# A change to a kernel

A Trainium2 kernel in Tile. Each change is traced through the code before it is run; then its result is given, and at the end why.

## The inputs

From the reference program:

~~~python
D_MODEL = 1024
BATCH = 1
SEQ = 256
DEPTH = 2
N_MIXERS = 2
HEAD_DIM = 64
N_HEADS = D_MODEL // HEAD_DIM
ATTN_WIDTH = N_HEADS * HEAD_DIM
ROPE_THETA = 10000.0
NORM_EPS = 1e-6
NSA_KV_HEADS = 2
NSA_GROUP = N_HEADS // NSA_KV_HEADS
NSA_KV_WIDTH = NSA_KV_HEADS * HEAD_DIM
NSA_BRANCHES = 3
CMP_LEN = 32
CMP_STRIDE = 16
CMP_HIDDEN = 256
SLC_LEN = 64
SLC_TOP = 16
WIN_LEN = 512
NSA_IN = ATTN_WIDTH + 6 * NSA_KV_WIDTH + ATTN_WIDTH + NSA_BRANCHES * N_HEADS
SLC_Q_BLOCK = 32
WIN_Q_BLOCK = 128
DIL_PATTERNS = ((128, 1), (512, 4), (2048, 16))
DIL_GROUP_HEADS = (N_HEADS - 2 * (N_HEADS // 3), N_HEADS // 3, N_HEADS // 3)
DIL_IN = 4 * ATTN_WIDTH
DIL_Q_BLOCK = 32
kernel_name = "hybrid_nsa_dilated_adaln_trunk"
_drawn_inputs = setup_inputs
def setup_inputs(seed: int = 0) -> dict:
    key = jax.random.key(seed)
    ks = jax.random.split(key, 16)
    n_a = len(range(0, DEPTH, N_MIXERS))
    n_b = len(range(1, DEPTH, N_MIXERS))
    D = D_MODEL
    def nrm(k, shape, s):
        return jax.random.normal(k, shape, jnp.float32) * s
    return {
        "x": nrm(ks[0], (BATCH, SEQ, D), 1.0),
        "c": nrm(ks[1], (BATCH, D), 1.0),
        "norm_g": 1.0 + nrm(ks[2], (DEPTH, D), 0.05),
        "ada_w": nrm(ks[3], (DEPTH, D, 3 * D), 0.5 * D ** -0.5),
        "ada_b": nrm(ks[4], (DEPTH, 3 * D), 0.02),
        "nsa_w_in": nrm(ks[5], (n_a, D, NSA_IN), D ** -0.5),
        "nsa_pe_k": nrm(ks[6], (n_a, CMP_LEN, HEAD_DIM), 0.1),
        "nsa_pe_v": nrm(ks[7], (n_a, CMP_LEN, HEAD_DIM), 0.1),
        "nsa_ck_w1": nrm(ks[8], (n_a, CMP_LEN * HEAD_DIM, CMP_HIDDEN), (CMP_LEN * HEAD_DIM) ** -0.5),
        "nsa_ck_w2": nrm(ks[9], (n_a, CMP_HIDDEN, HEAD_DIM), CMP_HIDDEN ** -0.5),
        "nsa_cv_w1": nrm(ks[10], (n_a, CMP_LEN * HEAD_DIM, CMP_HIDDEN), (CMP_LEN * HEAD_DIM) ** -0.5),
        "nsa_cv_w2": nrm(ks[11], (n_a, CMP_HIDDEN, HEAD_DIM), CMP_HIDDEN ** -0.5),
        "nsa_w_out": nrm(ks[12], (n_a, ATTN_WIDTH, D), ATTN_WIDTH ** -0.5),
        "dil_w_in": nrm(ks[13], (n_b, D, DIL_IN), D ** -0.5),
        "dil_w_out": nrm(ks[14], (n_b, ATTN_WIDTH, D), ATTN_WIDTH ** -0.5),
        "final_g": 1.0 + nrm(ks[15], (D,), 0.05),
    }
def setup_inputs(seed=0):
    import zlib
    import numpy as np
    out = dict(_drawn_inputs(seed))
    spreads = {}
    factors = {'norm_g': 5.12,
     'ada_b': 4.402,
     'nsa_pe_k': 8.0,
     'nsa_pe_v': 8.0,
     'nsa_ck_w1': 4.085,
     'nsa_ck_w2': 4.026}
    for name, (base, spread) in spreads.items():
        noise = np.random.default_rng([zlib.crc32(name.encode()), seed]).standard_normal(out[name].shape)
        drawn = base * np.exp(spread * noise) if base else spread * noise
        out[name] = jnp.asarray(drawn.astype(out[name].dtype))
    for name, factor in factors.items():
        out[name] = (out[name] * factor).astype(out[name].dtype)
    return out
~~~

## The kernel

This version passes the check below.

~~~python
import math
from contextlib import ExitStack
import concourse.bass as bass
import concourse.tile as tile
from concourse import mybir
from concourse._compat import with_exitstack
F32 = mybir.dt.float32
F32R = mybir.dt.float32r
AF = mybir.ActivationFunctionType
ALU = mybir.AluOpType
AX = mybir.AxisListType
T, D, NH, DH = 256, 1024, 16, 64
EPS = 1e-6
NEG = -1e30
CO = {}
_off = 0
for _n, _w in (("ident", 128), ("rope", 256), ("causal", 256), ("g0", 256), ("g1", 256), ("g2", 256),
               ("cmask", 32), ("bd", 8), ("sel", 32), ("ginv", 3), ("gsel", 512)):
    CO[_n] = (_off, _off + _w)
    _off += _w
CW = _off
GRP = (0, 6, 11, 16)
def const_table():
    import numpy as np
    t = np.zeros((128, CW), np.float32)
    def put(n, a):
        t[:, CO[n][0]:CO[n][1]] = a.reshape(128, -1)
    put("ident", np.eye(128, dtype=np.float32))
    half = DH // 2
    inv = np.float32(10000.0) ** (-np.arange(half, dtype=np.float32) / np.float32(half))
    ang = np.arange(T, dtype=np.float32)[:, None] * inv[None, :]
    co, si = np.cos(ang), np.sin(ang)
    tab = np.concatenate([co, co, -si, si], axis=1).reshape(2, 128, 128)
    put("rope", np.ascontiguousarray(tab.transpose(1, 0, 2)))
    q = np.arange(128)[:, None] + 128
    s = np.arange(256)[None, :]
    d = q - s
    neg = np.float32(NEG)
    zero = np.float32(0)
    put("causal", np.where(d >= 0, zero, neg))
    put("g0", np.where((d >= 0) & (d <= 128), zero, neg))
    put("g1", np.where((d >= 0) & (d % 4 == 0), zero, neg))
    put("g2", np.where((d >= 0) & (d % 16 == 0), zero, neg))
    tt = (np.arange(128)[:, None, None] + 128 * np.arange(2)[None, :, None])
    n = np.arange(16)[None, None, :]
    put("cmask", np.where((16 * n + 31 <= tt) & (n < 15), zero, neg))
    p = np.arange(128)[:, None]
    put("bd", (p // 16 == np.arange(8)[None, :]).astype(np.float32))
    put("sel", (p % 32 == np.arange(32)[None, :]).astype(np.float32))
    put("ginv", np.broadcast_to(np.array([1 / 6, 1 / 5, 1 / 5], np.float32), (128, 3)))
    gs = np.zeros((128, 4, 128), np.float32)
    for j, (a, b) in enumerate(((0, 0), (1, 1), (1, 2), (2, 2))):
        gs[a, j, :64] = 1
        gs[b, j, 64:] = 1
    put("gsel", gs)
    return t
@with_exitstack
def trunk_kernel(ctx: ExitStack, tc: tile.TileContext, x, c, norm_g, ada_w, ada_b, w_in, pe_k, pe_v,
                 ck1, ck2, cv1, cv2, w_out, dw_in, dw_out, final_g, consts, out):
    nc = tc.nc
    PS = bass.MemoryType.PSUM
    one = ctx.enter_context(tc.tile_pool(name="one", bufs=1))
    wk = ctx.enter_context(tc.tile_pool(name="wk", bufs=2))
    pp = ctx.enter_context(tc.tile_pool(name="pp", bufs=1, space=PS))
    ctx.enter_context(tc.manual_schedule(engines={mybir.EngineType.SP}))
    V, S, G, PE = nc.vector, nc.scalar, nc.gpsimd, nc.tensor
    uid = [0]
    BUFS = {"a4": 11, "hl4": 3, "w2": 7, "pt": 4, "raw": 5, "wh": 4, "wl": 4, "w1": 4, "sm": 8}
    def sb(shape, tag, dt=F32):
        uid[0] += 1
        return wk.tile(shape, dt, name=f"{tag}_{uid[0]}", tag=tag, bufs=BUFS[tag])
    def cst(shape, name, dt=F32):
        return one.tile(shape, dt, name=name)
    PB = {"lin": 3, "s": 2, "t": 2, "o": 1}
    def ps(tag, shape=(128, 512), dt=F32):
        uid[0] += 1
        return pp.tile(list(shape), dt, name=f"ps{tag}_{uid[0]}", tag=tag, bufs=PB[tag])
    def f32(ap):
        return ap.bitcast(F32)
    def split(raw, dve_share=0.25):
        h, l = sb(list(raw.shape), "wh", F32R), sb(list(raw.shape), "wl", F32R)
        S.activation(h, raw, AF.Copy)
        n = raw.shape[-1]
        a = int(round(n * dve_share / 16)) * 16
        if a:
            V.tensor_tensor(l[..., :a], raw[..., :a], f32(h[..., :a]), op=ALU.subtract)
        if a < n:
            G.tensor_tensor(l[..., a:], raw[..., a:], f32(h[..., a:]), op=ALU.subtract)
        return h, l
    vec = cst([72, 128], "vec")
    nc.sync.dma_start(vec[0:8, :], c.rearrange("o (k p) -> (o k) p", p=128))
    ct = cst([128, CW], "ct")
    nc.sync.dma_start(ct[:, 0:128], consts[:, 0:128])
    ident = ct[:, 0:128]
    nc.scalar.dma_start(vec[8:24, :], norm_g.rearrange("l (k p) -> (l k) p", p=128))
    nc.scalar.dma_start(vec[24:72, :], ada_b.rearrange("l (k p) -> (l k) p", p=128))
    xs = [cst([128, D], f"x{i}") for i in range(2)]
    for i in range(2):
        nc.sync.dma_start(xs[i], x[128 * i:128 * (i + 1), :])
    def cc(n, a=0, b=None):
        lo, hi = CO[n]
        return ct[:, lo + a:(hi if b is None else lo + b)]
    ones = cst([128, 128], "ones")
    V.memset(ones, 1.0)
    mhalf = cst([128, 1], "mhalf")
    V.memset(mhalf, -0.5)
    identr = cst([128, 128], "identr", F32R)
    V.tensor_copy(identr, ident)
    adav = ada_w.rearrange("l (k p) (s n) -> l p k s n", p=128, s=3)
    front = {}
    def load_front(k):
        rows = slice(128 * k, 128 * (k + 1))
        a = []
        for b in range(2):
            t_ = sb([128, 4, 2, 128], "a4")
            for s in range(2):
                nc.sync.dma_start(t_[:, :, s, :], adav[0, :, 4 * b:4 * b + 4, s, 128 * k:128 * (k + 1)])
            a.append(t_)
        r1 = sb([128, 944], "raw")
        nc.sync.dma_start(r1[:, 0:640], w_in[rows, 0:640])
        nc.sync.dma_start(r1[:, 640:688], w_in[rows, 2816:2864])
        nc.sync.dma_start(r1[:, 688:944], w_in[rows, 1024:1280])
        r2 = sb([128, 512], "raw")
        nc.sync.dma_start(r2, w_in[rows, 1280:1792])
        front[k] = a, r1, r2
    pv = ps("t")
    PE.transpose(pv[:, 0:72], vec, ident[0:72, 0:72])
    vT = cst([128, 72], "vT")
    V.tensor_copy(vT, pv[:, 0:72])
    cs = cst([128, 8], "cs")
    ce = cst([128, 8], "ce")
    S.activation(ce, vT[:, 0:8], AF.Exp, scale=-1.0)
    V.tensor_scalar(ce, ce, 1.0, None, op0=ALU.add)
    V.reciprocal(ce, ce)
    V.tensor_tensor(cs, ce, vT[:, 0:8], op=ALU.mult)
    b1 = cst([128, 2, 8], "b1")
    for l in range(2):
        V.tensor_scalar(b1[:, l, :], vT[:, 24 + 24 * l + 8:24 + 24 * l + 16], 1.0, None, op0=ALU.add)
    def bshift(l, k):
        return vT[:, 24 + 24 * l + k:24 + 24 * l + k + 1]
    def gcol(l, k):
        return vT[:, 8 + 8 * l + k:8 + 8 * l + k + 1]
    Acol = cst([128, 2, 8], "Acol")
    Bcol = cst([128, 2, 8], "Bcol")
    def normed(xt):
        t_ = sb([128, D], "a4")
        ss = sb([128, 4], "sm")
        S.activation(t_, xt, AF.Square, accum_out=ss[:, 0:1])
        G.tensor_scalar(ss[:, 1:2], ss[:, 0:1], 1.0 / D, EPS, op0=ALU.mult, op1=ALU.add)
        G.tensor_tensor(ss[:, 2:3], ss[:, 1:2], mhalf, op=ALU.pow)
        return t_, ss[:, 2:3]
    hHt = cst([128, 8, T], "hH", F32R)
    hLt = cst([128, 8, T], "hL", F32R)
    xnT = [sb([128, 4, T], "a4") for _ in range(2)]
    xn = []
    for i in range(2):
        t_, r = normed(xs[i])
        V.tensor_scalar(t_, xs[i], r, None, op0=ALU.mult)
        xn.append(t_)
    for kk in range(4):
        p = ps("t")
        for j in range(2):
            for i in range(2):
                PE.transpose(p[:, j * 256 + i * 128:j * 256 + (i + 1) * 128],
                             xn[i][:, (2 * kk + j) * 128:(2 * kk + j + 1) * 128], ident)
        S.activation(xnT[kk // 2][:, 2 * (kk % 2):2 * (kk % 2) + 2, :], p.rearrange("p (a b) -> p a b", a=2), AF.Copy)
    acc = {}
    for i in range(2):
        acc["A", i] = ps("lin")
    acc["B", 0] = ps("lin")
    acc["B", 1] = ps("o")
    for i in range(2):
        acc["C", i] = ps("s")
    for k in range(8):
        load_front(k)
    for k in range(8):
        a, r1, r2 = front[k]
        g = sb([128, 2, 128], "w1")
        V.tensor_scalar(g, a[0][:, 0], cs[:, 0:1], None, op0=ALU.mult)
        for r in range(1, 8):
            V.scalar_tensor_tensor(g, a[r // 4][:, r % 4], cs[:, r:r + 1], g, op0=ALU.mult, op1=ALU.add)
        pc = ps("t")
        for s in range(2):
            PE.matmul(pc[:, s:s + 1], g[:, s, :], ones[:, 0:1], start=True, stop=True)
        V.tensor_scalar(Bcol[:, 0, k:k + 1], pc[:, 0:1], bshift(0, k), None, op0=ALU.add)
        V.tensor_scalar(Acol[:, 0, k:k + 1], pc[:, 1:2], b1[:, 0, k:k + 1], gcol(0, k), op0=ALU.add, op1=ALU.mult)
        hf = sb([128, T], "w1")
        V.tensor_scalar(hf, xnT[k // 4][:, k % 4, :], Acol[:, 0, k:k + 1], Bcol[:, 0, k:k + 1],
                        op0=ALU.mult, op1=ALU.add)
        S.activation(hHt[:, k, :], hf, AF.Copy)
        V.tensor_tensor(hLt[:, k, :], hf, f32(hHt[:, k, :]), op=ALU.subtract)
        w1h, w1l = split(r1, 0.0)
        w2h, w2l = split(r2, 0.0)
        for n, wh, wl, lo, hi in (("A", w1h, w1l, 0, 512), ("B", w1h, w1l, 512, 944), ("C", w2h, w2l, 0, 512)):
            for i in range(2):
                tk = slice(128 * i, 128 * (i + 1))
                o = acc[n, i][:, 0:hi - lo]
                PE.matmul(o, hHt[:, k, tk], wh[:, lo:hi], start=(k == 0), stop=False)
                PE.matmul(o, hLt[:, k, tk], wh[:, lo:hi], start=False, stop=False)
                PE.matmul(o, hHt[:, k, tk], wl[:, lo:hi], start=False, stop=(k == 7))
    nc.sync.dma_start(ct[:, 128:CW], consts[:, 128:CW])
    def load_chunk(w, lo, hi):
        ts = []
        for b in range(4):
            r = sb([128, 2, hi - lo], "raw")
            nc.sync.dma_start(r, w[256 * b:256 * (b + 1), lo:hi].rearrange("(k p) n -> p k n", p=128))
            ts.append(r)
        return ts
    def lin_tok(ts, n, share=0.25):
        hs = [split(r, share) for r in ts]
        for i in range(2):
            o = ps("lin")[:, 0:n]
            tk = slice(128 * i, 128 * (i + 1))
            for k in range(8):
                h, l = hs[k // 2]
                kk = k % 2
                PE.matmul(o, hHt[:, k, tk], h[:, kk, :], start=(k == 0), stop=False)
                PE.matmul(o, hLt[:, k, tk], h[:, kk, :], start=False, stop=False)
                PE.matmul(o, hHt[:, k, tk], l[:, kk, :], start=False, stop=(k == 7))
            yield o
    def split_chunk(ts, share=0.25):
        return [split(r, share) for r in ts]
    def lin_feat(hs, b):
        o = ps("lin")[:, 0:T]
        cb = slice(128 * b, 128 * (b + 1))
        for k in range(8):
            h, l = hs[k // 2]
            kk = k % 2
            PE.matmul(o, h[:, kk, cb], hHt[:, k, :], start=(k == 0), stop=False)
            PE.matmul(o, h[:, kk, cb], hLt[:, k, :], start=False, stop=False)
            PE.matmul(o, l[:, kk, cb], hHt[:, k, :], start=False, stop=(k == 7))
        return o
    def rope(src, i, n):
        lo = CO["rope"][0] + 128 * i
        cosb = ct[:, lo:lo + 64][:, None, :].to_broadcast([128, n, 64])
        s0 = ct[:, lo + 64:lo + 96][:, None, :].to_broadcast([128, n, 32])
        s1 = ct[:, lo + 96:lo + 128][:, None, :].to_broadcast([128, n, 32])
        t1 = sb([128, n, 64], "w2")
        t2 = sb([128, n, 64], "w2")
        V.tensor_tensor(t1, src, cosb, op=ALU.mult)
        V.tensor_tensor(t2[:, :, 0:32], src[:, :, 32:64], s0, op=ALU.mult)
        V.tensor_tensor(t2[:, :, 32:64], src[:, :, 0:32], s1, op=ALU.mult)
        G.tensor_tensor(t1, t1, t2, op=ALU.add)
        return t1
    def q_stack(src, i, n, dst):
        qf = rope(src, i, n)
        hl = sb([128, n, 128], "hl4", F32R)
        S.activation(hl[:, :, 0:64], qf, AF.Copy)
        G.tensor_tensor(hl[:, :, 64:128], qf, f32(hl[:, :, 0:64]), op=ALU.subtract)
        for a, m, d in dst:
            p = ps("t", dt=F32R).rearrange("p (a b) -> p a b", a=4)
            for j in range(m):
                PE.transpose(p[:, j, :], hl[:, a + j, :], identr)
            V.tensor_copy(d[:, :, 128 * i:128 * (i + 1)], f32(p[:, 0:m, :]))
    def k_stack(src, i, n, dst):
        kf = rope(src, i, n)
        kb = kf[:, :, None, :].to_broadcast([128, n, 2, 64])
        kh = sb([128, n, 2, 64], "hl4", F32R)
        kl = sb([128, n, 2, 64], "hl4", F32R)
        S.activation(kh, kb, AF.Copy)
        G.tensor_tensor(kl, kb, f32(kh), op=ALU.subtract)
        for a, dH, dL in dst:
            for srct, d, eng in ((kh, dH, 0), (kl, dL, 1)):
                p = ps("t", dt=F32R).rearrange("p (a b) -> p a b", a=4)
                for j in range(4):
                    PE.transpose(p[:, j, :], srct[:, a + j].rearrange("p a b -> p (a b)"), identr)
                d = d[:, :, 128 * i:128 * (i + 1)]
                if eng:
                    S.activation(d, f32(p), AF.Copy)
                else:
                    V.tensor_copy(d, f32(p))
    gHt = cst([128, 8, T], "gH", F32R)
    gLt = cst([128, 8, T], "gL", F32R)
    qst = [sb([128, 4, T], "a4", F32R) for _ in range(4)]
    kHH = sb([128, 2, 2, T], "a4", F32R)
    kLL = sb([128, 2, 2, T], "a4", F32R)
    qpT = [sb([128, 4, T], "a4") for _ in range(2)]
    v0 = cst([128, 2, 2, 2, 64], "v0")
    ge = cst([128, 2, NH, 3], "ge")
    AK = [cst([128, 2, 288], f"ak{j}") for j in range(2)]
    for j in range(2):
        G.memset(AK[j][:, :, 255:288], 0.0)
    cd = [sb([128, 4, 2, 64], "w2") for i in range(2)]
    def q_plain(src, i, n, pr):
        qp = sb([128, n, 64], "w2")
        S.activation(qp, src, AF.Copy)
        a = 0
        while a < n // 2:
            pa = pr + a
            m = min(n // 2 - a, 4 - pa % 4)
            p = ps("t").rearrange("p (a b) -> p a b", a=4)
            for j in range(m):
                PE.transpose(p[:, j, :], qp[:, 2 * (a + j):2 * (a + j) + 2, :].rearrange("p a b -> p (a b)"), ident)
            S.activation(qpT[pa // 4][:, pa % 4:pa % 4 + m, 128 * i:128 * (i + 1)], p[:, 0:m, :], AF.Copy)
            a += m
    for i in range(2):
        B = acc["B", i]
        q2 = B[:, 0:128].rearrange("p (h d) -> p h d", d=64)
        S.activation(ge[:, i].rearrange("p a b -> p (a b)"), B[:, 128:176], AF.Exp, scale=-1.0)
        V.tensor_scalar(ge[:, i], ge[:, i], 1.0, None, op0=ALU.add)
        S.activation(cd[i], B[:, 176:432].rearrange("p (a d) -> p a d", d=64)[:, :, None, :].to_broadcast([128, 4, 2, 64]),
                     AF.Copy)
        q_plain(q2, i, 2, 4)
        q_stack(q2, i, 2, [(0, 2, qst[2][:, 0:2, :])])
    for i in range(2):
        C = acc["C", i].rearrange("p (s kv g d) -> p s kv g d", s=2, kv=2, g=2)
        S.activation(v0[:, i], C[:, :, 1], AF.Copy)
        kt = sb([128, 4, 64], "w2")
        S.activation(kt.rearrange("p (s g) d -> p s g d", s=2), C[:, :, 0], AF.Copy)
        k_stack(kt, i, 4, [(0, kHH.rearrange("p s g t -> p (s g) t"), kLL.rearrange("p s g t -> p (s g) t"))])
    for i in range(2):
        A = acc["A", i].rearrange("p (h d) -> p h d", d=64)
        q_plain(A, i, 8, 0)
        q_stack(A, i, 8, [(0, 4, qst[0]), (4, 4, qst[1])])
    for i, o in enumerate(lin_tok(load_chunk(w_in, 640, 1024), 384)):
        q6 = o.rearrange("p (h d) -> p h d", d=64)
        q_plain(q6, i, 6, 5)
        q_stack(q6, i, 6, [(0, 2, qst[2][:, 2:4, :]), (2, 4, qst[3])])
    def load_w1(w):
        ts = []
        for b in range(4):
            r = sb([128, 4, 256], "raw")
            nc.sync.dma_start(r, w[512 * b:512 * (b + 1), :].rearrange("(k p) n -> p k n", p=128))
            ts.append(r)
        return ts
    pe2 = cst([32, 128], "pe2")
    nc.scalar.dma_start(pe2[0:16, :], pe_k.rearrange("(j r) d -> j (r d)", r=2))
    nc.scalar.dma_start(pe2[16:32, :], pe_v.rearrange("(j r) d -> j (r d)", r=2))
    w2d = cst([128, 2, 2, 64], "w2d")
    w2v = cst([128, 2, 64], "w2v")
    ck2v = ck2.rearrange("(b p) d -> p b d", p=128)
    for j in range(2):
        nc.scalar.dma_start(w2d[:, :, j, :], ck2v)
    nc.scalar.dma_start(w2v, cv2.rearrange("(b p) d -> p b d", p=128))
    w1 = [load_w1(ck1), load_w1(cv1)]
    pt = ps("t")
    PE.transpose(pt[:, 0:32], pe2, ident[0:32, 0:32])
    peT = cst([128, 2, 16], "peT")
    V.tensor_copy(peT, pt[:, 0:32].rearrange("p (a b) -> p a b", a=2))
    h1T = ps("o").rearrange("p (kv b m) -> p kv b m", kv=2, b=8)
    for kv in range(2):
        p = ps("t").rearrange("p (g t) -> p g t", g=2)
        for g in range(2):
            for i in range(2):
                PE.transpose(p[:, g, 128 * i:128 * (i + 1)], cd[i][:, 2 * kv + g].rearrange("p a b -> p (a b)"), ident)
        S.activation(AK[kv][0:64, :, 0:256], p[0:64], AF.Copy)
        S.activation(AK[kv][64:128, :, 0:255], p[64:128, :, 1:256], AF.Copy)
        blk = sb([128, 16, 2, 16], "w2")
        av = AK[kv].rearrange("p g (n s r) -> p g n s r", s=8, r=2)
        for b in range(2):
            src = av[:, :, b:16 + b, :, 0].rearrange("p g n s -> p s g n")
            for g in range(2):
                V.tensor_tensor(blk[:, 8 * b:8 * b + 8, g], src[:, :, g],
                                peT[:, kv, 8 * b:8 * b + 8][:, :, None].to_broadcast([128, 8, 16]), op=ALU.add)
        ph = ps("s")
        for j in range(16):
            q = j % 4
            PE.matmul(ph[32 * q:32 * q + 32, 0:256], blk[:, j].rearrange("p a b -> p (a b)"),
                      w1[kv][j // 4][:, j % 4, :], start=(j < 4), stop=(j >= 12), skip_group_check=True)
        h1 = sb([128, 256], "w1")
        S.activation(h1, ph[:, 0:256], AF.Copy)
        for b in range(2):
            PE.matmul(h1T[:, kv, b, 0:32], h1[:, 128 * b:128 * (b + 1)], cc("sel"), start=True, stop=True)
    hv = h1T[:, :, 0:2, :]
    e1 = cst([128, 2, 2, 32], "e1")
    sl = cst([128, 2, 2, 32], "sl")
    S.activation(e1, hv, AF.Exp, scale=-1.0)
    V.tensor_scalar(e1, e1, 1.0, None, op0=ALU.add)
    V.reciprocal(e1, e1)
    V.tensor_tensor(sl, hv, e1, op=ALU.mult)
    svd = sb([128, 4, 8, 16], "w2")
    G.tensor_copy(svd, sl[:, 1].rearrange("p b (g n) -> p (b g) n", g=2)[:, :, None, :].to_broadcast([128, 4, 8, 16]))
    pk = ps("t")
    for b in range(2):
        PE.matmul(pk[:, 0:32], w2d[:, b].rearrange("p a d -> p (a d)"), sl[:, 0, b, :], start=(b == 0), stop=(b == 1))
    kbd = cst([128, 2, 32], "kbd")
    G.memset(kbd, 0.0)
    for j in range(2):
        V.tensor_copy(kbd[64 * j:64 * j + 64, :, 16 * j:16 * j + 16],
                      pk[64 * j:64 * j + 64, 0:32].rearrange("p (g n) -> p g n", g=2))
    vbd = sb([128, 2, 8, 64], "a4")
    for g in range(2):
        pvv = ps("o")
        for b in range(2):
            PE.matmul(pvv[:, 0:64], svd[:, 2 * b + g].rearrange("p a b -> p (a b)"), w2v[:, b, :],
                      start=(b == 0), stop=(b == 1))
        V.tensor_tensor(vbd[:, g], pvv[:, 0:64][:, None, :].to_broadcast([128, 8, 64]),
                        cc("bd")[:, :, None].to_broadcast([128, 8, 64]), op=ALU.mult)
    pcT = cst([128, 2, T], "pcT")
    for i in range(2):
        tk = slice(128 * i, 128 * (i + 1))
        p = ps("s")
        for a in range(8):
            PE.matmul(p[:, 32 * a:32 * a + 32], qpT[a // 4][:, a % 4, tk], kbd[:, a // 4, :], start=True, stop=True)
        sc = sb([128, 16, 16], "w1")
        pvw = p[:, 0:256].rearrange("p (h n) -> p h n", h=16)
        V.scalar_tensor_tensor(sc, pvw, 0.125, cc("cmask", 16 * i, 16 * i + 16)[:, None, :].to_broadcast([128, 16, 16]),
                               op0=ALU.mult, op1=ALU.add)
        mx = sb([128, 4, 16], "sm")
        V.tensor_reduce(mx[:, 0], sc, axis=AX.X, op=ALU.max)
        V.tensor_scalar(mx[:, 0], mx[:, 0], -1e29, None, op0=ALU.max)
        V.tensor_tensor(sc, sc, mx[:, 0][:, :, None].to_broadcast([128, 16, 16]), op=ALU.subtract)
        S.activation(sc, sc, AF.Exp)
        V.tensor_reduce(mx[:, 1], sc, axis=AX.X, op=ALU.add)
        V.tensor_scalar(mx[:, 1], mx[:, 1], 0.5, None, op0=ALU.max)
        V.tensor_tensor(mx[:, 2], mx[:, 1], ge[:, i, :, 0], op=ALU.mult)
        V.reciprocal(mx[:, 3], mx[:, 2])
        V.tensor_tensor(sc, sc, mx[:, 3][:, :, None].to_broadcast([128, 16, 16]), op=ALU.mult)
        p = ps("t")
        for g in range(2):
            PE.transpose(p[:, 128 * g:128 * g + 128], sc[:, 8 * g:8 * g + 8, :].rearrange("p a b -> p (a b)"), ident)
        S.activation(pcT[:, :, tk], p[:, 0:256].rearrange("p (g t) -> p g t", g=2), AF.Copy)
    causal = cc("causal")
    zr = [sb([128, 4, T], "a4") for _ in range(2)]
    def z0_block(hs, p):
        o = lin_feat(hs, p % 4)
        th = sb([128, T], "w1")
        S.activation(th, o, AF.Tanh, scale=0.5)
        V.scalar_tensor_tensor(zr[p // 4][:, p % 4, :], th, 1.0, o, op0=ALU.add, op1=ALU.mult)
    def pair0(pr):
        g = pr // 4
        for i in range(2):
            W = 128 * (i + 1)
            tk = slice(128 * i, 128 * (i + 1))
            nb = i + 1
            am = sb([128, 2, 2], "sm")
            den = sb([128, 2, 2], "sm")
            pts = []
            for hh in range(2):
                h = 2 * pr + hh
                sp = ps("s")[:, 0:2 * W].rearrange("p (s w) -> p s w", s=2)
                q_ = qst[h // 4][:, h % 4, tk]
                PE.matmul(sp, q_, kHH[:, :, g, 0:W], start=True, stop=False)
                PE.matmul(sp, q_, kLL[:, :, g, 0:W], start=False, stop=True)
                pt = sb([128, 2, 256], "pt")
                for s in range(2):
                    V.tensor_tensor_reduce(pt[:, s, 0:W], sp[:, s], causal[:, 256 - W:256], -0.125, 3e38,
                                           op0=ALU.add, op1=ALU.min, accum_out=am[:, hh, s:s + 1])
                    S.activation(pt[:, s, 0:W], pt[:, s, 0:W], AF.Exp, scale=-1.0, bias=am[:, hh, s:s + 1],
                                 accum_out=den[:, hh, s:s + 1])
                pts.append(pt)
            rr = sb([128, 2, 2], "sm")
            V.tensor_tensor(rr, den, ge[:, i, 2 * pr:2 * pr + 2, 1:3], op=ALU.mult)
            V.reciprocal(rr, rr)
            o = ps("o")
            for hh in range(2):
                pt = pts[hh]
                for s in range(2):
                    G.tensor_scalar(pt[:, s, 0:W], pt[:, s, 0:W], rr[:, hh, s:s + 1], 0.0, op0=ALU.mult, op1=ALU.add)
                p = ps("t").rearrange("p (a b) -> p a b", a=4)
                for s in range(2):
                    for b in range(nb):
                        PE.transpose(p[:, nb * s + b, :], pt[:, s, 128 * b:128 * (b + 1)], ident)
                pT = sb([128, 4, 128], "w2")
                if hh:
                    S.activation(pT[:, 0:2 * nb], p[:, 0:2 * nb], AF.Copy)
                else:
                    V.tensor_copy(pT[:, 0:2 * nb], p[:, 0:2 * nb])
                for s in range(2):
                    for b in range(nb):
                        PE.matmul(o[64 * hh:64 * hh + 64, 0:128], v0[:, b, s, g, :], pT[:, nb * s + b, :],
                                  start=(s == 0 and b == 0), stop=False, skip_group_check=True)
            PE.matmul(o[:, 0:128], vbd[:, g, 2 * (pr % 4):2 * (pr % 4) + 2, :].rearrange("p a d -> p (a d)"),
                      pcT[:, g, tk], start=False, stop=True, skip_group_check=True)
            gf = sb([128, 128], "w1")
            V.scalar_tensor_tensor(gf, o[:, 0:128], 0.5, zr[pr // 4][:, pr % 4, tk], op0=ALU.mult, op1=ALU.mult)
            S.activation(gHt[:, pr, tk], gf, AF.Copy)
            V.tensor_tensor(gLt[:, pr, tk], gf, f32(gHt[:, pr, tk]), op=ALU.subtract)
    def gemv(l, lo):
        g = sb([128, 512], "w2")
        for b in range(4):
            r = sb([128, 2, 512], "raw")
            nc.sync.dma_start(r, ada_w[l, 256 * b:256 * (b + 1), lo:lo + 512].rearrange("(k p) n -> p k n", p=128))
            for kk in range(2):
                k = 2 * b + kk
                if k == 0:
                    V.tensor_scalar(g, r[:, kk], cs[:, 0:1], None, op0=ALU.mult)
                else:
                    V.scalar_tensor_tensor(g, r[:, kk], cs[:, k:k + 1], g, op0=ALU.mult, op1=ALU.add)
        return g
    def bcast_row(dst, row):
        nc.sync.dma_start(dst, bass.AP(tensor=row.tensor, offset=row.offset, ap=[[0, 128], [1, D]]))
    gate = cst([128, D], "gate")
    def make_gate(l, n):
        if n == 0:
            bcast_row(gate, ada_b[l, 2 * D:3 * D])
        g = gemv(l, 2048 + 512 * n)
        p = ps("lin")
        PE.matmul(p, ones, g, start=True, stop=True)
        cols = slice(512 * n, 512 * (n + 1))
        V.tensor_tensor(gate[:, cols], p, gate[:, cols], op=ALU.add)
    def make_AB(l, q):
        g = gemv(l, 512 * q)
        p = ps("lin")
        for j in range(4):
            PE.matmul(p[:, j:j + 1], g[:, 128 * j:128 * (j + 1)], ones[:, 0:1], start=True, stop=True)
        kk = slice(4 * (q % 2), 4 * (q % 2) + 4)
        lo = 24 + 24 * l + 4 * q
        if q < 2:
            V.tensor_tensor(Bcol[:, l, kk], p[:, 0:4], vT[:, lo:lo + 4], op=ALU.add)
        else:
            V.tensor_tensor(Acol[:, l, kk], p[:, 0:4], b1[:, l, kk], op=ALU.add)
            V.tensor_tensor(Acol[:, l, kk], Acol[:, l, kk], vT[:, 8 * l + 4 * q:8 * l + 4 * q + 4], op=ALU.mult)
    for pr in range(8):
        if pr % 4 == 0:
            zh = split_chunk(load_chunk(w_in, 1792 + 128 * pr, 1792 + 128 * pr + 512))
        z0_block(zh, pr)
        pair0(pr)
        if pr < 2:
            make_gate(0, pr)
        elif pr < 6:
            make_AB(1, pr - 2)
    def out_proj(w, after):
        oacc = {(n, i): ps("s" if (n, i) == (1, 1) else "lin") for i in range(2) for n in range(2)}
        def step(k, i):
            h, lo = hs[k]
            tk = slice(128 * i, 128 * (i + 1))
            for n in range(2):
                cols = slice(512 * n, 512 * (n + 1))
                o = oacc[n, i]
                PE.matmul(o, gHt[:, k, tk], h[:, cols], start=(k == 0), stop=False)
                PE.matmul(o, gLt[:, k, tk], h[:, cols], start=False, stop=False)
                PE.matmul(o, gHt[:, k, tk], lo[:, cols], start=False, stop=(k == 7))
        hs = {}
        for k in range(8):
            r = sb([128, D], "raw")
            nc.sync.dma_start(r, w[128 * k:128 * (k + 1), :])
            hs[k] = split(r, 0.5)
            step(k, 0)
            if k < 4:
                step(k, 1)
        for i in range(2):
            if i:
                for k in range(4, 8):
                    step(k, 1)
            for n in range(2):
                cols = slice(512 * n, 512 * (n + 1))
                t_ = sb([128, 512], "w2")
                V.tensor_tensor(t_, oacc[n, i], gate[:, cols], op=ALU.mult)
                V.tensor_tensor(xs[i][:, cols], xs[i][:, cols], t_, op=ALU.add)
            after(i)
    def norm1(i):
        t_, r = normed(xs[i])
        V.tensor_scalar(t_, xs[i], r, None, op0=ALU.mult)
        tk = slice(128 * i, 128 * (i + 1))
        for kk in range(2):
            p = ps("t").rearrange("p (a b) -> p a b", a=4)
            for j in range(4):
                k = 4 * kk + j
                PE.transpose(p[:, j, :], t_[:, 128 * k:128 * (k + 1)], ident)
            for j in range(4):
                k = 4 * kk + j
                hf = sb([128, 128], "w1")
                V.tensor_scalar(hf, p[:, j, :], Acol[:, 1, k:k + 1], Bcol[:, 1, k:k + 1], op0=ALU.mult, op1=ALU.add)
                S.activation(hHt[:, k, tk], hf, AF.Copy)
                V.tensor_tensor(hLt[:, k, tk], hf, f32(hHt[:, k, tk]), op=ALU.subtract)
    out_proj(w_out, norm1)
    o32 = [sb([128, 4, T], "a4") for _ in range(2)]
    am1 = cst([128, 2, NH], "am1")
    den1 = cst([128, 2, NH], "den1")
    def proj1(lo):
        for o in lin_tok(load_chunk(dw_in, lo, lo + 512), 512):
            yield o.rearrange("p (h d) -> p h d", d=64)
    def heads1(cq):
        kh = [sb([128, 4, T], "a4", F32R) for _ in range(2)]
        kl = [sb([128, 4, T], "a4", F32R) for _ in range(2)]
        for i, o in enumerate(proj1(1024 + 512 * cq)):
            k_stack(o, i, 8, [(0, kh[0], kl[0]), (4, kh[1], kl[1])])
        qq = [sb([128, 4, T], "a4", F32R) for _ in range(2)]
        for i, o in enumerate(proj1(512 * cq)):
            q_stack(o, i, 8, [(0, 4, qq[0]), (4, 4, qq[1])])
        v1 = sb([128, 2, 8, 64], "a4")
        for i, o in enumerate(proj1(2048 + 512 * cq)):
            S.activation(v1[:, i], o, AF.Copy)
        for ph in range(4):
            pr = 4 * cq + ph
            for i in range(2):
                W = 128 * (i + 1)
                nb = i + 1
                tk = slice(128 * i, 128 * (i + 1))
                pt = sb([128, 2, 256], "pt")
                rr = sb([128, 2], "sm")
                for hh in range(2):
                    hl = 2 * ph + hh
                    h = 2 * pr + hh
                    gi = 0 if h < GRP[1] else (1 if h < GRP[2] else 2)
                    mk = cc(f"g{gi}")
                    sp = ps("s")[:, 0:W]
                    PE.matmul(sp, qq[hl // 4][:, hl % 4, tk], kh[hl // 4][:, hl % 4, 0:W], start=True, stop=False)
                    PE.matmul(sp, qq[hl // 4][:, hl % 4, tk], kl[hl // 4][:, hl % 4, 0:W], start=False, stop=True)
                    V.tensor_tensor_reduce(pt[:, hh, 0:W], sp, mk[:, 256 - W:256], -0.125, 3e38, op0=ALU.add,
                                           op1=ALU.min, accum_out=am1[:, i, h:h + 1])
                    S.activation(pt[:, hh, 0:W], pt[:, hh, 0:W], AF.Exp, scale=-1.0, bias=am1[:, i, h:h + 1],
                                 accum_out=den1[:, i, h:h + 1])
                V.reciprocal(rr, den1[:, i, 2 * pr:2 * pr + 2])
                for hh in range(2):
                    G.tensor_scalar(pt[:, hh, 0:W], pt[:, hh, 0:W], rr[:, hh:hh + 1], 0.0, op0=ALU.mult, op1=ALU.add)
                p = ps("t").rearrange("p (a b) -> p a b", a=4)
                for hh in range(2):
                    for b in range(nb):
                        PE.transpose(p[:, nb * hh + b, :], pt[:, hh, 128 * b:128 * (b + 1)], ident)
                pT = sb([128, 4, 128], "w2")
                if i:
                    S.activation(pT[:, 0:2 * nb], p[:, 0:2 * nb], AF.Copy)
                else:
                    V.tensor_copy(pT[:, 0:2 * nb], p[:, 0:2 * nb])
                o = ps("o")
                for hh in range(2):
                    for b in range(nb):
                        PE.matmul(o[64 * hh:64 * hh + 64, 0:128], v1[:, b, 2 * ph + hh, :], pT[:, nb * hh + b, :],
                                  start=(b == 0), stop=(b == nb - 1), skip_group_check=True)
                S.activation(o32[pr // 4][:, pr % 4, tk], o[:, 0:128], AF.Copy)
    heads1(0)
    make_gate(1, 0)
    make_gate(1, 1)
    heads1(1)
    alT = cst([3, T], "alT")
    pal = ps("t")
    for i in range(2):
        a = sb([128, 2, 16], "sm")
        w_ = sb([128, 16], "sm")
        V.tensor_reduce(w_[:, 0:1], am1[:, i], axis=AX.X, op=ALU.min)
        S.activation(a[:, 0], am1[:, i], AF.Exp, scale=-1.0, bias=w_[:, 0:1])
        V.tensor_tensor(a[:, 1], a[:, 0], den1[:, i], op=ALU.mult)
        for gi in range(3):
            V.tensor_reduce(w_[:, 4 + gi:5 + gi], a[:, 1, GRP[gi]:GRP[gi + 1]], axis=AX.X, op=ALU.add)
        V.tensor_tensor(w_[:, 8:11], w_[:, 4:7], cc("ginv"), op=ALU.mult)
        V.tensor_reduce(w_[:, 1:2], w_[:, 8:11], axis=AX.X, op=ALU.add)
        V.reciprocal(w_[:, 2:3], w_[:, 1:2])
        V.tensor_scalar(w_[:, 12:15], w_[:, 8:11], w_[:, 2:3], 3.0, op0=ALU.mult, op1=ALU.mult)
        PE.transpose(pal[0:3, 128 * i:128 * (i + 1)], w_[:, 12:15], ident)
    V.tensor_copy(alT, pal[0:3, 0:T])
    aB = cst([128, 4, T], "aB")
    for half in range(2):
        p = ps("t").rearrange("p (a t) -> p a t", a=2)
        for j in range(2):
            PE.matmul(p[:, j, :], ct[0:3, CO["gsel"][0] + 128 * (2 * half + j):CO["gsel"][0] + 128 * (2 * half + j + 1)],
                      alT, start=True, stop=True)
        S.activation(aB[:, 2 * half:2 * half + 2, :], p, AF.Copy, scale=0.5)
    PG = (0, 0, 0, 1, 1, 2, 3, 3)
    for pr in range(8):
        if pr % 4 == 0:
            zh = split_chunk(load_chunk(dw_in, 3072 + 128 * pr, 3072 + 128 * pr + 512))
        o = lin_feat(zh, pr % 4)
        th = sb([128, T], "w1")
        S.activation(th, o, AF.Tanh, scale=0.5)
        V.scalar_tensor_tensor(th, th, 1.0, o, op0=ALU.add, op1=ALU.mult)
        ao = sb([128, T], "w1")
        G.tensor_tensor(ao, o32[pr // 4][:, pr % 4, :], aB[:, PG[pr], :], op=ALU.mult)
        V.tensor_tensor(th, th, ao, op=ALU.mult)
        S.activation(gHt[:, pr, :], th, AF.Copy)
        V.tensor_tensor(gLt[:, pr, :], th, f32(gHt[:, pr, :]), op=ALU.subtract)
    fg = sb([128, D], "a4")
    bcast_row(fg, final_g)
    def finish(i):
        y, r = normed(xs[i])
        V.scalar_tensor_tensor(y, xs[i], r, fg, op0=ALU.mult, op1=ALU.mult)
        nc.sync.dma_start(out[0, 128 * i:128 * (i + 1), :], y)
    out_proj(dw_out, finish)
_INS = ["x", "c", "norm_g", "ada_w", "ada_b", "nsa_w_in", "nsa_pe_k", "nsa_pe_v", "nsa_ck_w1", "nsa_ck_w2",
        "nsa_cv_w1", "nsa_cv_w2", "nsa_w_out", "dil_w_in", "dil_w_out", "final_g"]
_DROP = {"x", "nsa_w_in", "nsa_pe_k", "nsa_pe_v", "nsa_ck_w1", "nsa_ck_w2", "nsa_cv_w1", "nsa_cv_w2", "nsa_w_out",
         "dil_w_in", "dil_w_out"}
_OUTS = [((1, 256, 1024), "float32")]
def build_program(arrays_only=False, **inputs):
    import numpy as _np
    arrays = {}
    for name in _INS:
        a = _np.ascontiguousarray(inputs[name])
        if name in _DROP:
            a = a[0]
        arrays[f"in_{name}_dram"] = a
    arrays["in_consts_dram"] = const_table()
    return arrays
def kernel(**inputs):
    import numpy as _np
    import concourse.bacc as _bacc
    import concourse.tile as _tile
    from concourse import mybir as _mybir
    from concourse.bass_utils import run_bass_kernel_spmd as _run
    nc = _bacc.Bacc("TRN2", target_bir_lowering=False, num_devices=1)
    arrays = build_program(**inputs)
    args = [nc.dram_tensor(n, a.shape, _mybir.dt.from_np(a.dtype), kind="ExternalInput").ap()
            for n, a in arrays.items()]
    for i, (shape, dtype) in enumerate(_OUTS):
        args.append(nc.dram_tensor(f"out_{i}_dram", shape, _mybir.dt.from_np(_np.dtype(dtype)),
                                   kind="ExternalOutput").ap())
    with _tile.TileContext(nc) as tc:
        trunk_kernel(tc, *args)
    r = _run(nc, [arrays], core_ids=[0])
    got = tuple(r.results[0][f"out_{i}_dram"] for i in range(len(_OUTS)))
    return got[0]
~~~

## The check

Each version is built for the chip and then run in the instruction-level simulator with its race detector on. The run must end, and the outputs must be finite and agree with the reference within bounds. A version can fail by a data race, a semaphore race, a deadlock, NaN or inf, wrong values, a read of memory that it has not written, or a refusal by the build. The simulator fills memory that was never written with NaN and refuses most reads of bytes that still belong to an earlier tile. Tile gives a tile its slot at its first write; tiles of one tag take their slots in the order in which the code first writes them, while other ready work may be reordered; a deadlock over slots is found when the kernel is built.

## Change 1, to the kernel above

~~~diff
--- before.py
+++ after.py
@@ -65,7 +65,7 @@
     ctx.enter_context(tc.manual_schedule(engines={mybir.EngineType.SP}))
     V, S, G, PE = nc.vector, nc.scalar, nc.gpsimd, nc.tensor
     uid = [0]
-    BUFS = {"a4": 11, "hl4": 3, "w2": 7, "pt": 4, "raw": 5, "wh": 4, "wl": 4, "w1": 4, "sm": 8}
+    BUFS = {"a4": 11, "hl4": 3, "w2": 7, "pt": 4, "raw": 5, "wh": 4, "wl": 4, "w1": 6, "sm": 8}
     def sb(shape, tag, dt=F32):
         uid[0] += 1
         return wk.tile(shape, dt, name=f"{tag}_{uid[0]}", tag=tag, bufs=BUFS[tag])
@@ -175,13 +175,18 @@
         load_front(k)
     for k in range(8):
         a, r1, r2 = front[k]
-        g = sb([128, 2, 128], "w1")
-        V.tensor_scalar(g, a[0][:, 0], cs[:, 0:1], None, op0=ALU.mult)
-        for r in range(1, 8):
-            V.scalar_tensor_tensor(g, a[r // 4][:, r % 4], cs[:, r:r + 1], g, op0=ALU.mult, op1=ALU.add)
+        g = [sb([128, 2, 128], "w1") for _ in range(2)]
+        for r in range(4):
+            for b in range(2):
+                q = 4 * b + r
+                if r == 0:
+                    V.tensor_scalar(g[b], a[b][:, r], cs[:, q:q + 1], None, op0=ALU.mult)
+                else:
+                    V.scalar_tensor_tensor(g[b], a[b][:, r], cs[:, q:q + 1], g[b], op0=ALU.mult, op1=ALU.add)
         pc = ps("t")
         for s in range(2):
-            PE.matmul(pc[:, s:s + 1], g[:, s, :], ones[:, 0:1], start=True, stop=True)
+            for b in range(2):
+                PE.matmul(pc[:, s:s + 1], g[b][:, s, :], ones[:, 0:1], start=(b == 0), stop=(b == 1))
         V.tensor_scalar(Bcol[:, 0, k:k + 1], pc[:, 0:1], bshift(0, k), None, op0=ALU.add)
         V.tensor_scalar(Acol[:, 0, k:k + 1], pc[:, 1:2], b1[:, 0, k:k + 1], gcol(0, k), op0=ALU.add, op1=ALU.mult)
         hf = sb([128, T], "w1")
@@ -277,13 +282,11 @@
     qpT = [sb([128, 4, T], "a4") for _ in range(2)]
     v0 = cst([128, 2, 2, 2, 64], "v0")
     ge = cst([128, 2, NH, 3], "ge")
-    AK = [cst([128, 2, 288], f"ak{j}") for j in range(2)]
+    AK = [sb([128, 2, 288], "hl4") for j in range(2)]
     for j in range(2):
         G.memset(AK[j][:, :, 255:288], 0.0)
     cd = [sb([128, 4, 2, 64], "w2") for i in range(2)]
-    def q_plain(src, i, n, pr):
-        qp = sb([128, n, 64], "w2")
-        S.activation(qp, src, AF.Copy)
+    def q_plain(qp, i, n, pr):
         a = 0
         while a < n // 2:
             pa = pr + a
@@ -293,29 +296,47 @@
                 PE.transpose(p[:, j, :], qp[:, 2 * (a + j):2 * (a + j) + 2, :].rearrange("p a b -> p (a b)"), ident)
             S.activation(qpT[pa // 4][:, pa % 4:pa % 4 + m, 128 * i:128 * (i + 1)], p[:, 0:m, :], AF.Copy)
             a += m
+    def q_copy(src, n):
+        qp = sb([128, n, 64], "w2")
+        S.activation(qp, src, AF.Copy)
+        return qp
+    qp0, qp8, kts = [], [], []
     for i in range(2):
         B = acc["B", i]
-        q2 = B[:, 0:128].rearrange("p (h d) -> p h d", d=64)
+        qp8.append(q_copy(B[:, 0:128].rearrange("p (h d) -> p h d", d=64), 2))
         S.activation(ge[:, i].rearrange("p a b -> p (a b)"), B[:, 128:176], AF.Exp, scale=-1.0)
         V.tensor_scalar(ge[:, i], ge[:, i], 1.0, None, op0=ALU.add)
         S.activation(cd[i], B[:, 176:432].rearrange("p (a d) -> p a d", d=64)[:, :, None, :].to_broadcast([128, 4, 2, 64]),
                      AF.Copy)
-        q_plain(q2, i, 2, 4)
-        q_stack(q2, i, 2, [(0, 2, qst[2][:, 0:2, :])])
-    for i in range(2):
+    for i in range(2):
+        qp0.append(q_copy(acc["A", i].rearrange("p (h d) -> p h d", d=64), 8))
         C = acc["C", i].rearrange("p (s kv g d) -> p s kv g d", s=2, kv=2, g=2)
-        S.activation(v0[:, i], C[:, :, 1], AF.Copy)
         kt = sb([128, 4, 64], "w2")
-        S.activation(kt.rearrange("p (s g) d -> p s g d", s=2), C[:, :, 0], AF.Copy)
-        k_stack(kt, i, 4, [(0, kHH.rearrange("p s g t -> p (s g) t"), kLL.rearrange("p s g t -> p (s g) t"))])
-    for i in range(2):
-        A = acc["A", i].rearrange("p (h d) -> p h d", d=64)
-        q_plain(A, i, 8, 0)
-        q_stack(A, i, 8, [(0, 4, qst[0]), (4, 4, qst[1])])
-    for i, o in enumerate(lin_tok(load_chunk(w_in, 640, 1024), 384)):
-        q6 = o.rearrange("p (h d) -> p h d", d=64)
+        V.tensor_copy(kt.rearrange("p (s g) d -> p s g d", s=2), C[:, :, 0])
+        kts.append(kt)
+        V.tensor_copy(v0[:, i], C[:, :, 1])
+    zh = split_chunk(load_chunk(w_in, 1792, 2304))
+    qrest = load_chunk(w_in, 640, 1024)
+    for i in range(2):
+        k_stack(kts[i], i, 4, [(0, kHH.rearrange("p s g t -> p (s g) t"), kLL.rearrange("p s g t -> p (s g) t"))])
+    for i in range(2):
+        q_stack(qp0[i], i, 8, [(0, 4, qst[0]), (4, 4, qst[1])])
+        q_plain(qp0[i], i, 8, 0)
+    zr = [sb([128, 4, T], "a4") for _ in range(2)]
+    def z0_block(hs, p):
+        o = lin_feat(hs, p % 4)
+        th = sb([128, T], "w1")
+        S.activation(th, o, AF.Tanh, scale=0.5)
+        V.scalar_tensor_tensor(zr[p // 4][:, p % 4, :], th, 1.0, o, op0=ALU.add, op1=ALU.mult)
+    for p_ in range(4):
+        z0_block(zh, p_)
+    for i in range(2):
+        q_stack(qp8[i], i, 2, [(0, 2, qst[2][:, 0:2, :])])
+        q_plain(qp8[i], i, 2, 4)
+    for i, o in enumerate(lin_tok(qrest, 384)):
+        q6 = q_copy(o.rearrange("p (h d) -> p h d", d=64), 6)
+        q_stack(q6, i, 6, [(0, 2, qst[2][:, 2:4, :]), (2, 4, qst[3])])
         q_plain(q6, i, 6, 5)
-        q_stack(q6, i, 6, [(0, 2, qst[2][:, 2:4, :]), (2, 4, qst[3])])
     def load_w1(w):
         ts = []
         for b in range(4):
@@ -411,12 +432,6 @@
             PE.transpose(p[:, 128 * g:128 * g + 128], sc[:, 8 * g:8 * g + 8, :].rearrange("p a b -> p (a b)"), ident)
         S.activation(pcT[:, :, tk], p[:, 0:256].rearrange("p (g t) -> p g t", g=2), AF.Copy)
     causal = cc("causal")
-    zr = [sb([128, 4, T], "a4") for _ in range(2)]
-    def z0_block(hs, p):
-        o = lin_feat(hs, p % 4)
-        th = sb([128, T], "w1")
-        S.activation(th, o, AF.Tanh, scale=0.5)
-        V.scalar_tensor_tensor(zr[p // 4][:, p % 4, :], th, 1.0, o, op0=ALU.add, op1=ALU.mult)
     def pair0(pr):
         g = pr // 4
         for i in range(2):
@@ -452,10 +467,7 @@
                     for b in range(nb):
                         PE.transpose(p[:, nb * s + b, :], pt[:, s, 128 * b:128 * (b + 1)], ident)
                 pT = sb([128, 4, 128], "w2")
-                if hh:
-                    S.activation(pT[:, 0:2 * nb], p[:, 0:2 * nb], AF.Copy)
-                else:
-                    V.tensor_copy(pT[:, 0:2 * nb], p[:, 0:2 * nb])
+                S.activation(pT[:, 0:2 * nb], p[:, 0:2 * nb], AF.Copy)
                 for s in range(2):
                     for b in range(nb):
                         PE.matmul(o[64 * hh:64 * hh + 64, 0:128], v0[:, b, s, g, :], pT[:, nb * s + b, :],
@@ -465,18 +477,18 @@
             gf = sb([128, 128], "w1")
             V.scalar_tensor_tensor(gf, o[:, 0:128], 0.5, zr[pr // 4][:, pr % 4, tk], op0=ALU.mult, op1=ALU.mult)
             S.activation(gHt[:, pr, tk], gf, AF.Copy)
-            V.tensor_tensor(gLt[:, pr, tk], gf, f32(gHt[:, pr, tk]), op=ALU.subtract)
+            G.tensor_tensor(gLt[:, pr, tk], gf, f32(gHt[:, pr, tk]), op=ALU.subtract)
     def gemv(l, lo):
-        g = sb([128, 512], "w2")
+        g = [sb([128, 512], "w2") for _ in range(2)]
         for b in range(4):
             r = sb([128, 2, 512], "raw")
             nc.sync.dma_start(r, ada_w[l, 256 * b:256 * (b + 1), lo:lo + 512].rearrange("(k p) n -> p k n", p=128))
             for kk in range(2):
                 k = 2 * b + kk
-                if k == 0:
-                    V.tensor_scalar(g, r[:, kk], cs[:, 0:1], None, op0=ALU.mult)
+                if b == 0:
+                    V.tensor_scalar(g[kk], r[:, kk], cs[:, k:k + 1], None, op0=ALU.mult)
                 else:
-                    V.scalar_tensor_tensor(g, r[:, kk], cs[:, k:k + 1], g, op0=ALU.mult, op1=ALU.add)
+                    V.scalar_tensor_tensor(g[kk], r[:, kk], cs[:, k:k + 1], g[kk], op0=ALU.mult, op1=ALU.add)
         return g
     def bcast_row(dst, row):
         nc.sync.dma_start(dst, bass.AP(tensor=row.tensor, offset=row.offset, ap=[[0, 128], [1, D]]))
@@ -486,14 +498,16 @@
             bcast_row(gate, ada_b[l, 2 * D:3 * D])
         g = gemv(l, 2048 + 512 * n)
         p = ps("lin")
-        PE.matmul(p, ones, g, start=True, stop=True)
+        for b in range(2):
+            PE.matmul(p, ones, g[b], start=(b == 0), stop=(b == 1))
         cols = slice(512 * n, 512 * (n + 1))
         V.tensor_tensor(gate[:, cols], p, gate[:, cols], op=ALU.add)
     def make_AB(l, q):
         g = gemv(l, 512 * q)
         p = ps("lin")
         for j in range(4):
-            PE.matmul(p[:, j:j + 1], g[:, 128 * j:128 * (j + 1)], ones[:, 0:1], start=True, stop=True)
+            for b in range(2):
+                PE.matmul(p[:, j:j + 1], g[b][:, 128 * j:128 * (j + 1)], ones[:, 0:1], start=(b == 0), stop=(b == 1))
         kk = slice(4 * (q % 2), 4 * (q % 2) + 4)
         lo = 24 + 24 * l + 4 * q
         if q < 2:
@@ -502,9 +516,10 @@
             V.tensor_tensor(Acol[:, l, kk], p[:, 0:4], b1[:, l, kk], op=ALU.add)
             V.tensor_tensor(Acol[:, l, kk], Acol[:, l, kk], vT[:, 8 * l + 4 * q:8 * l + 4 * q + 4], op=ALU.mult)
     for pr in range(8):
-        if pr % 4 == 0:
-            zh = split_chunk(load_chunk(w_in, 1792 + 128 * pr, 1792 + 128 * pr + 512))
-        z0_block(zh, pr)
+        if pr == 2:
+            zh = split_chunk(load_chunk(w_in, 2304, 2816))
+            for p_ in range(4, 8):
+                z0_block(zh, p_)
         pair0(pr)
         if pr < 2:
             make_gate(0, pr)
@@ -559,7 +574,7 @@
     am1 = cst([128, 2, NH], "am1")
     den1 = cst([128, 2, NH], "den1")
     def proj1(lo):
-        for o in lin_tok(load_chunk(dw_in, lo, lo + 512), 512):
+        for o in lin_tok(load_chunk(dw_in, lo, lo + 512), 512, 0.6):
             yield o.rearrange("p (h d) -> p h d", d=64)
     def heads1(cq):
         kh = [sb([128, 4, T], "a4", F32R) for _ in range(2)]
@@ -630,7 +645,7 @@
         V.tensor_scalar(w_[:, 12:15], w_[:, 8:11], w_[:, 2:3], 3.0, op0=ALU.mult, op1=ALU.mult)
         PE.transpose(pal[0:3, 128 * i:128 * (i + 1)], w_[:, 12:15], ident)
     V.tensor_copy(alT, pal[0:3, 0:T])
-    aB = cst([128, 4, T], "aB")
+    aB = sb([128, 4, T], "a4")
     for half in range(2):
         p = ps("t").rearrange("p (a t) -> p a t", a=2)
         for j in range(2):
@@ -640,7 +655,7 @@
     PG = (0, 0, 0, 1, 1, 2, 3, 3)
     for pr in range(8):
         if pr % 4 == 0:
-            zh = split_chunk(load_chunk(dw_in, 3072 + 128 * pr, 3072 + 128 * pr + 512))
+            zh = split_chunk(load_chunk(dw_in, 3072 + 128 * pr, 3072 + 128 * pr + 512), 0.6)
         o = lin_feat(zh, pr % 4)
         th = sb([128, T], "w1")
         S.activation(th, o, AF.Tanh, scale=0.5)
@@ -685,7 +700,7 @@
     for i, (shape, dtype) in enumerate(_OUTS):
         args.append(nc.dram_tensor(f"out_{i}_dram", shape, _mybir.dt.from_np(_np.dtype(dtype)),
                                    kind="ExternalOutput").ap())
-    with _tile.TileContext(nc) as tc:
+    with _tile.TileContext(nc, schedule_with_timeline_sim=True) as tc:
         trunk_kernel(tc, *args)
     r = _run(nc, [arrays], core_ids=[0])
     got = tuple(r.results[0][f"out_{i}_dram"] for i in range(len(_OUTS)))
~~~

### Trace

1. Hunks in order.
 - `BUFS`: `w1` 4 to 6.
 - Front loop: `g` becomes two `w1` tiles, and `pc` columns accumulate over two matmuls.
 - `AK`: leaves pool `one` for tag `hl4` (3 slots). `q_plain` loses its own copy.
 - Evacuation: `q_copy` fills `qp8`, `qp0`; `kts` holds `kt` tiles (all tag `w2`, 7 slots).
 - `pair0`: `pT` copy always on ScalarE, `gLt` subtraction on GpSimd.
 - `gemv`: two `w2` tiles; `make_gate` and `make_AB` sum by matmul.
 - Second z half is made at `pr == 2`; shares become 0.6; `aB` moves to tag `a4`; a `TileContext` flag is added.

2. Front loop. Trip k=0: b=0 uses `a[0][:, r]` with q=0..3, b=1 uses `a[1][:, r]` with q=4..7, the old eight products. Column s of `pc` gets start at b=0 and stop at b=1. Column 1's start clears the written-bits of the bank over the quadrants written, as the Trainium skill states under "PSUM — Partial Sum Buffer", but column 0 has already finished both of its matmuls, and clearing bits leaves data alone. Trips 3 and 7 are identical in form. `w1` needs two g and one hf per trip, against six slots. The sums agree.

3. Space. `w1` tiles are at most 256 fp32, so two more slots add 2048 bytes per partition. `AK` leaving `one` gives back 2*2*288*4 = 4608 and `aB` gives back 4096. The `hl4` slot is 8*128*4 = 4096, larger than an `AK` tile at 2304. Space shrinks.

4. Evacuation loop, tag `w2`. Are seven slots enough? First writes in code order:
 - i=0 of the B loop: `qp8[0]` (slot 1), `cd[0]` (2).
 - i=1: `qp8[1]` (3), `cd[1]` (4).
 - i=0 of the A/C loop: `qp0[0]` (5), `kt` 0 (6).
 - i=1: `qp0[1]` (7), `kt` 1 (needs an eighth).
 `cd` is only named at its `sb` call; its write is the `S.activation(cd[i], ...)`, so the order holds. Earlier `w2` tiles: none are written before this loop, since the front uses `a4`, `raw`, `w1`, `wh`, `wl`, `sm`.

5. Which of the seven can be released before `V.tensor_copy(kt.rearrange(...), C[:, :, 0])` at i=1?
 - `kt` 0: read in `k_stack(kts[0], ...)` through `rope`, whose reads are `V.tensor_tensor(t1, src, cosb, ...)` and the two writes to `t2`. Both `t1` and `t2` are `w2` tiles that come after `kt` 1 in the tag's order, and need slots themselves.
 - `qp0[0]` and `qp0[1]`: read by `q_stack`, again through `rope` and new `w2` tiles, then by `q_plain`.
 - `qp8[0]`, `qp8[1]`: read in `q_stack(qp8[i], ...)`, same path.
 - `cd[0]`, `cd[1]`: read by the transposes in the `for kv in range(2)` loop. These write `ps("t")` tiles, which come after the `t` tiles of `k_stack` in that tag's order.
 `k_stack`'s `t` tiles need `kh`, `kh` needs `kf`, `kf` is `t1`. So `cd` cannot be read before `t1` is written, and `t1` waits behind `kt` 1. The ring is closed: `kt` 1 needs a slot, every holder's last reader lies behind a later `w2` tile.

6. Could reordering open it? Other ready work may move, but the first writes of one tag keep code order. Even `t1` going ahead of `kt` 1 would find no slot, with all seven held. The old code made and consumed `qp` and `kt` within each trip, so only the two `cd` tiles stayed live; the count of eight is new.

7. Tag `hl4`, three slots. `G.memset(AK[j][:, :, 255:288], 0.0)` writes both `AK` tiles before any stack, so two slots are held until `V.tensor_tensor(blk..., src[:, :, g], ...)` reads them in the compression. Then `k_stack` writes `kh` (slot 3) and `kl`, which finds none. `kh` is read by `G.tensor_tensor(kl, kb, f32(kh), ...)`, so it cannot go before `kl` is written. The `AK` releases need `cd` transposes into `t` tiles that follow `kl`'s own `t` tile. A second ring, independent of the first.

8. Remaining order on `raw`, `wh`, `wl`. `zh` loads 4 raw tiles, its splits release them, then `qrest` loads 4; 5 slots serve. `zh` holds four `wh` and four `wl` until the four `z0_block` calls, which read only `hHt`, `hLt`; `lin_tok(qrest)` splits afterwards. No ring there.

9. Tag `a4`: `qst` 4, `kHH`, `kLL`, `qpT` 2 make 8; `zr` 10; `vbd` 11 of 11, as many as before with `zr` moved ahead of `vbd`. `aB` is written after the last heads' tiles are read. This fits.

10. `gemv`: `g[0]` takes k=0,2,4,6 and `g[1]` k=1,3,5,7; first writes at b=0 with `cs[:, k:k+1]`, last at b=3. `make_AB` column j starts and stops before column j+1. `gLt` on GpSimd reads `gf` and `gHt`, both SBUF, so the rule that GpSimd cannot touch PSUM is kept. `V.tensor_copy` from `C` takes one PSUM input.

11. Second z half: `pair0(0)` and `pair0(1)` read `zr[0]`, columns 0 and 1, written by the early four blocks; `z0_block(zh, 4..7)` fills `zr[1]` before `pair0(4)`. Values are sound. The builder side of `schedule_with_timeline_sim=True` is left out of the printed lines.

12. Weighing. Both rings are certain on any schedule that keeps each tag's first-write order: `w2` with eight live tiles over seven slots is met first, then `hl4` with `AK` twice plus `kh` and `kl` over three. Each is a wait for a slot that cannot be released, so the forecast is that the build finds a deadlock before any value is computed.

Verdict before the run: it deadlocks (chance of passing: 3 in 100).

### Result

The version deadlocked.

~~~text
DeadlockException: Deadlock detected!
Tile w2_131_651 (needed by I-652, InstTensorCopy from kernel.py::315) is waiting for a slot of tag 'w2' of pool 'wk' (bufs=7); all of that tag's slots are held by w2_124_632, w2_125_633, w2_126_634, w2_127_639, w2_128_644, w2_129_646, w2_130_649.
Tile wh_192_934 (needed by I-936, InstActivation from kernel.py::82) is waiting for a slot of tag 'wh' of pool 'wk' (bufs=4); all of that tag's slots are held by wh_136_662, wh_138_667, wh_140_672, wh_142_677.
Tile raw_217_1066 (needed by I-1067, InstDMACopy from kernel.py::344) is waiting for a slot of tag 'raw' of pool 'wk' (bufs=5); all of that tag's slots are held by raw_144_682, raw_145_684, raw_146_686, raw_147_688, raw_216_1064.
Tile pslin_180_874 (needed by I-875, InstMatmult from kernel.py::234) is waiting for a slot of tag 'lin' of pool 'pp' (bufs=3); all of that tag's slots are held by pslin_174_790, pslin_176_818, pslin_178_846.
If the tiles on a line above must be live at the same time, raise bufs= for their tag or give some of them another tag.
  line 703, in kernel: with _tile.TileContext(nc, schedule_with_timeline_sim=True) as tc:
~~~

## Trying a fix

Steps 4 and 5 found it: `w2_131_651` is `kt` 1, the eighth live tile over `bufs=7`; the `wh`, `raw` and `lin` lines wait behind it. `rope` adds `t1` and `t2`, so ten slots are needed. Step 7's unprinted `hl4` ring needs later `AK` writes.

~~~diff
--- before.py
+++ after.py
@@ -66,5 +66,5 @@
     V, S, G, PE = nc.vector, nc.scalar, nc.gpsimd, nc.tensor
     uid = [0]
-    BUFS = {"a4": 11, "hl4": 3, "w2": 7, "pt": 4, "raw": 5, "wh": 4, "wl": 4, "w1": 6, "sm": 8}
+    BUFS = {"a4": 11, "hl4": 3, "w2": 10, "pt": 4, "raw": 5, "wh": 4, "wl": 4, "w1": 6, "sm": 8}
     def sb(shape, tag, dt=F32):
         uid[0] += 1
@@ -283,7 +283,4 @@
     v0 = cst([128, 2, 2, 2, 64], "v0")
     ge = cst([128, 2, NH, 3], "ge")
-    AK = [sb([128, 2, 288], "hl4") for j in range(2)]
-    for j in range(2):
-        G.memset(AK[j][:, :, 255:288], 0.0)
     cd = [sb([128, 4, 2, 64], "w2") for i in range(2)]
     def q_plain(qp, i, n, pr):
@@ -359,4 +356,7 @@
     peT = cst([128, 2, 16], "peT")
     V.tensor_copy(peT, pt[:, 0:32].rearrange("p (a b) -> p a b", a=2))
+    AK = [sb([128, 2, 288], "hl4") for j in range(2)]
+    for j in range(2):
+        G.memset(AK[j][:, :, 255:288], 0.0)
     h1T = ps("o").rearrange("p (kv b m) -> p kv b m", kv=2, b=8)
     for kv in range(2):
~~~

Eight held `w2` tiles plus `t1` and `t2` fill ten slots, and each stack's `t1` and `t2` can be released before the next stack asks. `AK` is first written after every early stack, so three `hl4` slots serve. Three more `w2` slots add 6144 bytes and `w1` adds 2048, against 8704 given back by `AK` and `aB`: 512 below the passing kernel. The remaining risk is an order that the first deadlock hid, since blocks moved and the builder flag changed. Chance of passing: 86 in 100.

The patched version passed the check.

The run confirms that the patched version builds and passes the check; it was not run on a chip. The patch cures the fault for the check and keeps all the hoisted copies. It gives up the early `AK` memsets and 6144 bytes of `w2` space. Giving `t1` and `t2` a tag of two slots, with `w2` at eight, would be another place. No run tested the `AK` move alone, so the need to break the `hl4` ring rests on the code. The move is one way to break it; a fourth `hl4` slot would be another where the space allows.

## Why change 1 failed

Tiles of one tag are first written in code order, as the stated check says, so when a tag is full and every holder's last reader lies behind a later tile of that tag, no slot can be released. Before the change, each trip made and consumed its `qp` and `kt` before the next, and `AK` lay in pool `one`, outside the slots of `hl4`.

On a chip. The build stops while the instructions are being ordered, so no program exists and nothing reaches a chip.

The trace in hindsight. Steps 4 and 5 decided it, and the message confirms both the count and the waiting tile. The second ring, in step 7, follows from the code, but the build's message does not name it. The patched version does not have it, since both `AK` tiles are now written after the early stacks have taken their `hl4` tiles. Step 9 is wrong that `zr` as a whole moved ahead of `vbd`: only `zr[0]` is first written before it, and `zr[1]` is first written at `pr == 2`; the count of eleven stands. Step 11 left the effect of `schedule_with_timeline_sim=True` open; the patched version keeps that flag and passes.

To carry over. When evacuation copies are hoisted ahead of their consumers, count the tiles of each tag that are then live together, and check whether any holder's last reader needs a later tile of the same tag.
